# A change to a kernel

A Trainium2 kernel in Tile. Each change is traced through the code before it is run; then its result is given, and at the end why.

## The inputs

From the reference program:

~~~python
D_MODEL = 1024
BATCH = 1
SEQ = 1024
DEPTH = 1
CHUNK = 64
Q_BLOCK = 128
SB_HEADS = 8
SB_HEAD_DIM = 64
SB_WIDTH = SB_HEADS * SB_HEAD_DIM
GLA_HEADS = 4
GLA_KEY_WIDTH = D_MODEL // 2
GLA_VALUE_WIDTH = D_MODEL
GLA_DK = GLA_KEY_WIDTH // GLA_HEADS
GLA_DV = GLA_VALUE_WIDTH // GLA_HEADS
GLA_GATE_RANK = 16
GLA_GATE_TAU = 16.0
D_FF = 4 * D_MODEL
EPS = 1e-6
SPLIT_SIZES = (SB_WIDTH, SB_WIDTH, SB_WIDTH,
               GLA_KEY_WIDTH, GLA_KEY_WIDTH, GLA_VALUE_WIDTH, GLA_VALUE_WIDTH, GLA_GATE_RANK,
               D_MODEL, D_MODEL)
D_IN = 3 * SB_WIDTH + 2 * GLA_KEY_WIDTH + 2 * GLA_VALUE_WIDTH + GLA_GATE_RANK + 2 * D_MODEL
kernel_name = 'hybrid_stickbreak_gla_sqrelu_block'
_drawn_inputs = setup_inputs
def setup_inputs(seed: int = 0) -> dict:
    key = jax.random.key(seed)
    ks = jax.random.split(key, 16)
    f32 = jnp.float32
    def w(k, shape, fan_in):
        return jax.random.normal(k, shape, f32) * (fan_in ** -0.5)
    def gain(k, shape):
        return 1.0 + 0.02 * jax.random.normal(k, shape, f32)
    return {
        'x': jax.random.normal(ks[0], (BATCH, SEQ, D_MODEL), f32),
        'norm_mix': gain(ks[1], (DEPTH, D_MODEL)),
        'w_in': w(ks[2], (DEPTH, D_MODEL, D_IN), D_MODEL),
        'w_gate_up': w(ks[3], (DEPTH, GLA_GATE_RANK, GLA_KEY_WIDTH), GLA_GATE_RANK),
        'b_gate_up': 0.1 * jax.random.normal(ks[4], (DEPTH, GLA_KEY_WIDTH), f32),
        'gla_norm': gain(ks[5], (DEPTH, GLA_DV)),
        'w_proj_sb': w(ks[6], (DEPTH, SB_WIDTH, D_MODEL), SB_WIDTH),
        'w_proj_gla': w(ks[7], (DEPTH, GLA_VALUE_WIDTH, D_MODEL), GLA_VALUE_WIDTH),
        'w_out': w(ks[8], (DEPTH, D_MODEL, D_MODEL), D_MODEL),
        'norm_mlp': gain(ks[9], (DEPTH, D_MODEL)),
        'w_ff1': w(ks[10], (DEPTH, D_MODEL, D_FF), D_MODEL),
        'w_ff2': w(ks[11], (DEPTH, D_FF, D_MODEL), D_FF),
        'norm_final': gain(ks[12], (D_MODEL,)),
    }
def setup_inputs(seed=0):
    import zlib
    import numpy as np
    out = dict(_drawn_inputs(seed))
    spreads = {}
    factors = {'norm_mix': 3.29,
     'b_gate_up': 3.939,
     'gla_norm': 8.0,
     'norm_mlp': 10.855,
     'norm_final': 8.254}
    for name, (base, spread) in spreads.items():
        noise = np.random.default_rng([zlib.crc32(name.encode()), seed]).standard_normal(out[name].shape)
        drawn = base * np.exp(spread * noise) if base else spread * noise
        out[name] = __import__('jax').numpy.asarray(drawn.astype(out[name].dtype))
    for name, factor in factors.items():
        out[name] = (out[name] * factor).astype(out[name].dtype)
    return out
~~~

## The kernel

This version passes the check below. Parts that the changes do not touch are left out, as marked.

~~~python
from contextlib import ExitStack
import concourse.bass as bass
import concourse.tile as tile
from concourse import mybir
from concourse.masks import make_identity
from concourse._compat import with_exitstack
F32 = mybir.dt.float32
F32R = mybir.dt.float32r
I32 = mybir.dt.int32
AF = mybir.ActivationFunctionType
ALU = mybir.AluOpType
PSUM = bass.MemoryType.PSUM
DRAM = bass.MemoryType.DRAM
P = 128
T = 1024
D = 1024
NT = T // P
KT = D // P
HALF = 512
FF = 4096
NF = FF // P
EPS = 1e-6
SB_PAIRS = 4
SB_D = 64
G_HEADS = 4
DV = 256
RANK = 16
TAU = 16.0
LEVELS = (64, 32, 16, 8, 4, 2)
GLA_FILL = (1, 1, 0, 1, 1, 0, 1, 3)
VG_AHEAD = 1
VG_START = 2
MASK_AFTER = 4
WG_AFTER = 2
SB_GATES = (3, 2, 3)
SB_FILL = ((0, 1, 3, 2, 1, 2, 0, 1), (0, 1, 3, 1, 1, 1, 1, 1), (0, 1, 2, 2, 1, 2, 1, 1), (0, 2, 2, 2, 3, 1, 1, 1))
SBQ, SBK, SBV = 0, 512, 1024
GQ, GK, GV, GO, GL = 1536, 2048, 2560, 3584, 4608
GATE_A, GATE_B = 4624, 5648
@with_exitstack
def hybrid_block_kernel(ctx, tc, x, norm_mix, w_in, w_gate_up, b_gate_up, gla_norm, w_proj_sb, w_proj_gla,
# ... lines 42 to 45 left out
    w_out, w_ff1, w_ff2 = w_out[0], w_ff1[0], w_ff2[0]
    const = ctx.enter_context(tc.tile_pool(name="const", bufs=1))
    wp = ctx.enter_context(tc.tile_pool(name="wp", bufs=2))
    dram = ctx.enter_context(tc.tile_pool(name="dram", bufs=1, space=DRAM))
    small = ctx.enter_context(tc.tile_pool(name="small", bufs=4))
    nc.scalar.preload_act_table_set("natural_log_exp_and_others")
    ident = const.tile([P, P], F32, name="ident")
    make_identity(nc, ident)
    mhalf = const.tile([P, 1], F32, name="mhalf")
    nc.vector.memset(mhalf, -0.5)
    one = const.tile([P, 1], F32, name="one")
    nc.vector.memset(one, 1.0)
    mix_b = dram.tile([KT, P, T], F32, name="mix_b")
    gate_a = dram.tile([KT, P, T], F32, name="gate_a")
    gate_b = dram.tile([KT, P, T], F32, name="gate_b")
    o_gla = dram.tile([KT, P, T], F32, name="o_gla")
    def split_sb(hi, lo, src, hi_eng, lo_eng=nc.vector):
        if hi_eng is nc.scalar:
            nc.scalar.copy(out=hi, in_=src)
        else:
            hi_eng.tensor_copy(out=hi, in_=src)
        lo_eng.tensor_tensor(out=lo, in0=src, in1=hi.bitcast(F32), op=ALU.subtract)
    def load_w(shape, pieces, pool=None, tag="w", lo_eng=nc.vector, bufs=2):
        pool = pool or wp
        raw = wp.tile(shape, F32, tag="raw", name="raw", bufs=2)
        for dst, src in pieces(raw):
            nc.sync.dma_start(out=dst, in_=src)
        hi = pool.tile(shape, F32R, tag=tag + "hi", name="whi", bufs=bufs)
        lo = pool.tile(shape, F32R, tag=tag + "lo", name="wlo", bufs=bufs)
        split_sb(hi, lo, raw, nc.scalar, lo_eng)
        return hi, lo
    def load_cols(w, c0, nk=KT):
        return load_w([P, nk, P], lambda r: [(r, w[:, c0:c0 + P].rearrange("(k p) c -> p k c", p=P))])
    def load_nat(w, c0, pool=None, tag="w", lo_eng=nc.vector):
        return [load_w([P, 4, DV], lambda r: [(r, w[kh * 512:(kh + 1) * 512, c0:c0 + DV].rearrange("(k p) c -> p k c", p=P))],
                       pool=pool, tag=tag, lo_eng=lo_eng)
                for kh in range(2)]
    rstd_ins = []
    def rstd_of(ss, n):
        ms = small.tile([P, 1], F32, tag="ms", name="ms")
        if n == 1:
            nc.vector.tensor_scalar(out=ms, in0=ss, scalar1=EPS, scalar2=None, op0=ALU.add)
        else:
            nc.vector.scalar_tensor_tensor(out=ms, in0=ss[:, 0:1], scalar=EPS, in1=ss[:, 1:2], op0=ALU.add, op1=ALU.add)
        r = small.tile([P, 1], F32, tag="rstd", name="rstd")
        rstd_ins.append(nc.gpsimd.tensor_tensor(out=r, in0=ms, in1=mhalf, op=ALU.pow).ins)
        return r
    def square_sum(out, in_, ss, n):
        return nc.scalar.activation(out=out, in_=in_, func=AF.Square, scale=float(n) ** -0.5, accum_out=ss).ins
    def mm3(ps, sh, sl, mh, ml, first, last):
        nc.tensor.matmul(ps, lhsT=sh, rhs=mh, start=first, stop=False)
        nc.tensor.matmul(ps, lhsT=sh, rhs=ml, start=False, stop=False)
        nc.tensor.matmul(ps, lhsT=sl, rhs=mh, start=False, stop=last)
    big = ctx.enter_context(tc.tile_pool(name="big", bufs=1))
    def big_tiles(shape, name):
        return [tuple(big.tile(shape, F32R, tag=f"big_{t}{i}", name=f"{name}_{t}{i}") for t in ("hi", "lo")) for i in range(2)]
    ht = big_tiles([P, KT, HALF], "ht")
    ps_fill = ctx.enter_context(tc.tile_pool(name="ps_fill", bufs=2, space=PSUM))
    ps_stack = ExitStack()
    ps = ps_stack.enter_context(tc.tile_pool(name="ps", bufs=1, space=PSUM))
    def bank(shape, tag, bufs=1, name="bank"):
        return ps.tile(shape, F32, tag=tag, name=name, bufs=bufs)
    def transpose_hl(src, dst, tags, bufs=1):
        for kg in range(2):
            pt = (ps_fill if tags[kg] == "fill" else ps).tile([P, 4, P], F32, tag=tags[kg], name="pt", bufs=bufs)
            for j in range(4):
                nc.tensor.transpose(pt[:, j, :], src[kg][:, j * P:(j + 1) * P], ident)
            hi, lo = dst(kg)
            nc.scalar.copy(out=hi, in_=pt)
            nc.vector.tensor_tensor(out=lo, in0=pt, in1=hi.bitcast(F32), op=ALU.subtract)
    def proj_t(w, half):
        whi, wlo = w
        acc = ps_fill.tile([P, HALF], F32, tag="fill", name="mmt")
        hh, hl = ht[half]
        for k in range(KT):
            mm3(acc, whi[:, k, :], wlo[:, k, :], hh[:, k, :], hl[:, k, :], k == 0, k == KT - 1)
        return acc
    def proj_n(w, tt, n, ring="mm"):
        if ring == "fill":
            acc = ps_fill.tile([P, n], F32, tag="fill", name="mmn")
        else:
            acc = bank([P, n], "mm", 2, "mmn")
        sl = slice(tt % 4 * P, (tt % 4 + 1) * P)
        hh, hl = ht[tt // 4]
        per = KT // len(w)
        for k in range(KT):
            whi, wlo = w[k // per]
            mm3(acc, hh[:, k, sl], hl[:, k, sl], whi[:, k % per, :], wlo[:, k % per, :], k == 0, k == KT - 1)
        return acc
    stage = ctx.enter_context(tc.tile_pool(name="stage", bufs=2))
    fillers = []
    def fill(n=1):
        for _ in range(min(n, len(fillers))):
            fillers.pop(0)()
    def queue_unit(load, halves):
        w = []
        def half_unit(i):
            if not w:
                w.append(load())
            halves(w[0], i)
        for i in range(2):
            fillers.append(lambda i=i: half_unit(i))
    def queue_gate(c0, dst):
        def halves(w, half):
            acc = proj_t(w, half)
            raw = stage.tile([P, HALF], F32, tag="gate", name="gate", bufs=2)
            nc.scalar.copy(out=raw, in_=acc)
            nc.sync.dma_start(out=dst[:, half * HALF:(half + 1) * HALF], in_=raw)
        queue_unit(lambda: load_cols(w_in, c0), halves)
    gates = [(GATE_B + ct * P, gate_b[ct]) for ct in range(KT)] + [(GATE_A + ct * P, gate_a[ct]) for ct in range(KT)]
    gla_stack = ExitStack()
    gc = gla_stack.enter_context(tc.tile_pool(name="gc", bufs=1))
    gw = gla_stack.enter_context(tc.tile_pool(name="gw", bufs=1))
    NLEV = 7
    glow = gc.tile([96, T], F32R, name="glow")
# ... lines 161 to 164 left out
    def load_x(tt):
        halves = []
        for j in range(2):
            xt = gw.tile([P, HALF], F32, tag="lev", name="xt", bufs=NLEV)
            nc.sync.dma_start(out=xt, in_=x[tt * P:(tt + 1) * P, j * HALF:(j + 1) * HALF])
            halves.append(xt)
        x_tiles.append(halves)
    def norm_in(tt):
        halves = x_tiles[tt]
        ss = small.tile([P, 2], F32, tag="ss2", name="ss2")
        for j in range(2):
            junk = gw.tile([P, HALF], F32, tag="tmp", name="junk", bufs=2)
# ... lines 177 to 182 left out
        sl = slice(tt % 4 * P, (tt % 4 + 1) * P)
        hh, hl = ht[tt // 4]
        transpose_hl(halves, lambda kg: (hh[:, kg * 4:kg * 4 + 4, sl], hl[:, kg * 4:kg * 4 + 4, sl]),
                     (("sc", "tr"), ("st", "o"))[tt % 2])
    def load_vo(h, j, lo_eng=nc.vector):
        def pieces(r):
            rows = slice(2 * j * P, 2 * (j + 1) * P)
            return [(r[:, :, i * DV:(i + 1) * DV], w_in[rows, c0 + h * DV:c0 + (h + 1) * DV].rearrange("(k p) c -> p k c", p=P))
                    for i, c0 in enumerate((GV, GO))]
        return load_w([P, 2, 2 * DV], pieces, pool=gw, tag="wvo", lo_eng=lo_eng, bufs=4)
    load_x(0)
    for j in range(2):
        g = gw.tile([P, HALF], F32, tag="cs", name="g_mix", bufs=2)
# ... lines 196 to 201 left out
    for tt in range(1, NT):
# ... lines 203 to 205 left out
        if tt in (1, 2):
            vo.append(load_vo(0, tt + 1, nc.gpsimd))
    with tc.issue_after(norm_ins["act"][WG_AFTER]):
        bias_g = gc.tile([P, G_HEADS], F32, name="bias_g")
        nc.scalar.dma_start(out=bias_g, in_=b_gate_up[0].rearrange("(h p) -> p h", p=P))
        gain = gc.tile([P, 2], F32, name="gain")
        nc.scalar.dma_start(out=gain, in_=gla_norm[0].rearrange("(j p) -> p j", p=P))
        wg_raw = gw.tile([96, 512], F32, tag="lev", name="wg_raw", bufs=NLEV)
# ... lines 214 to 216 left out
    with tc.issue_after(norm_ins["dve"][WG_AFTER]):
        wg = gc.tile([96, 512], F32R, name="wg")
# ... lines 219 to 221 left out
    with tc.issue_after(rstd_ins[MASK_AFTER]):
        for H in (32, 16, 8, 4, 2, 1):
            nb = 64 // H
            mf = gw.tile([P, nb, H], F32, tag="on", name="mf", bufs=2)
# ... lines 226 to 230 left out
            mi = gc.tile([P, nb, H], I32, name=f"mask{H}")
            nc.vector.tensor_copy(out=mi, in_=mf)
            masks[H] = mi
        ones = gc.tile([P, P], F32R, name="ones")
        nc.gpsimd.memset(ones.bitcast(F32), 1.0)
    keep = gc.tile([P, 4, P], F32, name="keep")
    nc.gpsimd.memset(keep, 1.0)
    nc.gpsimd.memset(keep[:, :, 0:1], 0.0)
    wl_raw = gw.tile([P, KT, RANK], F32, tag="on", name="wl_raw", bufs=2)
    nc.scalar.dma_start(out=wl_raw, in_=w_in[:, GL:GL + RANK].rearrange("(k p) c -> p k c", p=P))
    wl = gw.tile([P, KT, 48], F32R, tag="lev", name="wl", bufs=NLEV)
    nc.gpsimd.memset(wl.bitcast(F32), 0.0)
    split_sb(wl[:, :, 0:RANK], wl[:, :, 32:48], wl_raw, nc.vector)
    def queue_gla_qk(h):
        res = [[None, None], [None, None]]
        def q_half(w, half):
            q1 = gw.tile([P, 4, 192], F32, tag="q1", name="q1", bufs=2)
            acc = proj_t(w, half)
            nc.scalar.mul(out=q1[:, :, 64:192], in_=acc.rearrange("p (c t) -> p c t", t=P), mul=float(P) ** -0.5)
            res[half][0] = q1
        def k_half(w, half):
            kT = gw.tile([P, 4, P], F32, tag="kT", name="kT", bufs=2)
            acc = proj_t(w, half)
            nc.scalar.copy(out=flat(kT), in_=acc)
            res[half][1] = kT
# ... lines 256 to 260 left out
    def flat(ap):
        return ap.rearrange("p c t -> p (c t)")
    def gla_pre(h, half, q1, kT):
        qv = q1[:, :, 64:192]
        cs = gw.tile([P, 4, P], F32, tag="cs", name="cs", bufs=2)
# ... lines 266 to 268 left out
        ab = gw.tile([P, HALF], F32, tag="tmp", name="ab", bufs=2)
# ... lines 270 to 272 left out
        la = gw.tile([P, HALF], F32, tag="la", name="la", bufs=1)
# ... lines 274 to 276 left out
        def fac(out, in_):
            nc.scalar.activation(out=out, in_=in_, func=AF.Exp, scale=1.0 / TAU)
# ... lines 279 to 283 left out
        e0 = gw.tile([P, 4, P], F32, tag="tmp", name="e0", bufs=2)
        fac(e0, cs)
        dec = gw.tile([P, 4], F32, tag="dec", name="dec", bufs=2)
        nc.vector.tensor_copy(out=dec, in_=e0[:, :, P - 1])
        nc.vector.tensor_tensor(out=e0, in0=e0, in1=qv, op=ALU.mult)
        qh_hi = gw.tile([P, 4, P], F32R, tag="qhh", name="qh_hi", bufs=1)
        qh_lo = gw.tile([P, 4, P], F32R, tag="qhl", name="qh_lo", bufs=1)
        split_sb(qh_hi, qh_lo, e0, nc.scalar)
        kh = gw.tile([P, 4, P], F32, tag="tmp", name="kh", bufs=2)
# ... lines 293 to 295 left out
        kt_hi = gw.tile([P, 4, P], F32R, tag="kth", name="kt_hi", bufs=1)
        kt_lo = gw.tile([P, 4, P], F32R, tag="ktl", name="kt_lo", bufs=1)
        pt = bank([P, 4, P], "tr", 1, "ptk")
        for j in range(4):
            nc.tensor.transpose(pt[:, j, :], kh[:, j, :], ident)
        nc.scalar.copy(out=kt_hi, in_=pt)
        nc.vector.tensor_tensor(out=kt_lo, in0=pt, in1=kt_hi.bitcast(F32), op=ALU.subtract)
        lev = {}
        for H in LEVELS:
            L = gw.tile([P, 4, P], F32, tag="lev", name=f"lev{H}", bufs=NLEV)
            def blk(ap):
                return ap.rearrange("p c (b two i) -> p c b two i", two=2, i=H)
            def side(ap, r):
                return blk(ap)[:, :, :, r, :]
            def merged(ap, r):
                return flat(ap).rearrange("p (b two i) -> p b two i", two=2, i=H)[:, :, r, :]
# ... lines 312 to 319 left out
        near_hi = gw.tile([P, 4, 192], F32R, tag="nrh", name="near_hi", bufs=1)
        near_lo = gw.tile([P, 4, 192], F32R, tag="nrl", name="near_lo", bufs=1)
# ... lines 322 to 324 left out
    def gla_vg(c, w):
        both = proj_n(w, c, 2 * DV)
        acc, psg = both[:, 0:DV], both[:, DV:2 * DV]
        v_hi = gw.tile([P, DV], F32R, tag="vhi", name="v_hi", bufs=3)
        v_lo = gw.tile([P, DV], F32R, tag="vlo", name="v_lo", bufs=3)
        nc.scalar.copy(out=v_hi, in_=acc)
        nc.vector.tensor_tensor(out=v_lo, in0=acc, in1=v_hi.bitcast(F32), op=ALU.subtract)
        sg = gw.tile([P, DV], F32, tag="silu", name="sg", bufs=3)
# ... lines 333 to 339 left out
    def gla_core(h, c, pre, vg):
# ... lines 341 to 353 left out
        sT = gw.tile([P, P], F32, tag="sT", name="sT", bufs=2)
        nc.vector.tensor_tensor(out=sT, in0=sc[:, 384:512], in1=ident, op=ALU.mult)
        nc.scalar.copy(out=sT[0:64, 64:128], in_=p64)
# ... lines 357 to 360 left out
        s_hi = gw.tile([P, P], F32R, tag="shi", name="s_hi", bufs=2)
        s_lo = gw.tile([P, P], F32R, tag="slo", name="s_lo", bufs=2)
# ... lines 363 to 368 left out
        if c < NT - 1:
            mm3(pk, kt_hi[:, j, :], kt_lo[:, j, :], v_hi, v_lo, True, True)
            sn = gw.tile([P, DV], F32, tag="state", name="sn", bufs=2)
# ... lines 372 to 376 left out
            n_hi = gw.tile([P, DV], F32R, tag="sthi", name="n_hi", bufs=2)
            n_lo = gw.tile([P, DV], F32R, tag="stlo", name="n_lo", bufs=2)
            split_sb(n_hi, n_lo, sn, nc.scalar)
            carry["state"] = (sn, n_hi, n_lo)
        on = gw.tile([P, DV], F32, tag="on", name="on", bufs=2)
        ss = small.tile([P, 1], F32, tag="ss", name="ss")
# ... lines 383 to 387 left out
        pt = carry["pt"]
        for d in range(2):
            nc.tensor.transpose(pt[:, d, c % 2, :], on[:, d * P:(d + 1) * P], ident)
        if c % 2 == 1:
            ot = gw.tile([P, 2, 256], F32, tag="ot", name="ot", bufs=2)
# ... lines 393 to 400 left out
    for half in range(2):
        sl = slice(half * HALF, (half + 1) * HALF)
        acc = bank([P, HALF], "mm", 2, "pgl")
# ... lines 404 to 406 left out
        gl = gw.tile([P, HALF], F32, tag="la", name="gl", bufs=1)
        nc.scalar.copy(out=gl[0:RANK, :], in_=acc[32:48, :])
        nc.vector.tensor_tensor(out=gl[0:RANK, :], in0=acc[0:RANK, :], in1=gl[0:RANK, :], op=ALU.add)
        nc.scalar.copy(out=glow[0:RANK, sl], in_=gl[0:RANK, :])
        nc.scalar.copy(out=glow[32:32 + RANK, sl], in_=gl[0:RANK, :])
# ... lines 412 to 442 left out
    xlow = ctx.enter_context(tc.tile_pool(name="xlow", bufs=1))
    o_sb = [xlow.tile([P, T], F32, tag=f"x{p}", name=f"o_sb{p}") for p in range(SB_PAIRS)]
    sb_stack = ExitStack()
    sp = sb_stack.enter_context(tc.tile_pool(name="sp", bufs=1))
    ps = sb_stack.enter_context(tc.tile_pool(name="ps_sb", bufs=1, space=PSUM))
    rows = (slice(0, 64), slice(64, 128))
    def queue_sb_values(g, res):
        w = []
        def value(tt):
            if not w:
                w.append(load_nat(w_in, SBV + g * DV))
            acc = proj_n(w[0], tt, DV, "fill")
            v2 = sp.tile([P, 4, 2, SB_D], F32R, tag="v2", name="v2", bufs=10)
            src = acc.rearrange("p (h d) -> p h d", d=SB_D)
            nc.scalar.copy(out=v2[:, :, 0, :], in_=src)
            nc.vector.tensor_tensor(out=v2[:, :, 1, :], in0=src, in1=v2[:, :, 0, :].bitcast(F32), op=ALU.subtract)
            res.insert(0, v2)
        return [lambda tt=tt: (value(tt + 1), value(tt)) for tt in range(NT - 2, -1, -2)]
    def queue_sb_qk(p):
        qs, ks, kl = [], [], []
        def q_half(w, half):
            if not qs:
                qs.extend(sp.tile([P, T], F32R, tag=f"qs{e}", name="qs", bufs=2) for e in range(2))
            sl = slice(half * HALF, (half + 1) * HALF)
            acc = proj_t(w, half)
            for e in range(2):
                me, other = rows[e], rows[1 - e]
                nc.scalar.copy(out=qs[e][me, sl], in_=acc[me, :])
                nc.vector.tensor_tensor(out=qs[e][other, sl], in0=acc[me, :], in1=qs[e][me, sl].bitcast(F32),
                                        op=ALU.subtract)
        def k_half(w, half):
            if not ks:
                ks.extend(sp.tile([P, T], F32R, tag=f"ks{e}", name="ks", bufs=2) for e in range(2))
                kl.extend(sp.tile([P, T], F32R, tag=f"kl{e}", name="kl", bufs=2) for e in range(2))
# ... lines 477 to 489 left out
    def sb_step(p, tp, e, qk, vs):
# ... lines 491 to 494 left out
        for i in range(2):
# ... lines 496 to 498 left out
            beta = sp.tile([P, width], F32, tag=f"beta{i}", name="beta", bufs=2)
            fail = sp.tile([P, width], F32, tag=f"fail{i}", name="fail", bufs=1)
# ... lines 501 to 518 left out
        for j0 in range(0, nblk, 2):
            pt = bank([P, 2, 2, P], "tr", 2, "ptw")
            w_hi = sp.tile([P, 2, 2, P], F32R, tag="w_hi", name="w_hi", bufs=2)
            w_lo = sp.tile([P, 2, 2, P], F32R, tag="w_lo", name="w_lo", bufs=2)
# ... lines 523 to 541 left out
        me, other = rows[e], rows[1 - e]
        nc.scalar.copy(out=oraw[me, :], in_=po[other, :])
        nc.vector.tensor_tensor(out=oraw[me, :], in0=po[me, :], in1=oraw[me, :], op=ALU.add)
    def sb_core(p, qk, vs, n_must):
        steps = [(tp, e) for tp in reversed(range(NT // 2)) for e in range(2)]
        given = 0
        for (tp, e), n in zip(steps, SB_FILL[p]):
            sb_step(p, tp, e, qk, vs)
            fill(n)
            given += n
        fill(n_must - given)
# ... lines 553 to 556 left out
    left = gates[n_gate:]
    for p in range(SB_PAIRS - 1):
        tail = fillers[:]
# ... lines 560 to 574 left out
    def load_b(half):
        bt.append(tuple(big.tile([P, KT, HALF], F32R, tag=f"big_{t}{half}", name=f"bt_{t}{half}") for t in ("hi", "lo")))
        for k in range(0, KT, 2):
            raw = wp.tile([P, 2, HALF], F32, tag="raw", name="raw", bufs=2)
            nc.sync.dma_start(out=raw, in_=o_gla[k:k + 2, :, half * HALF:(half + 1) * HALF].rearrange("k p t -> p k t"))
            split_sb(bt[half][0][:, k:k + 2, :], bt[half][1][:, k:k + 2, :], raw, nc.scalar)
    def queue_b(ct):
        def halves(w, half):
# ... lines 583 to 585 left out
            sg = stage.tile([P, HALF], F32, tag="gate", name="sg", bufs=2)
            nc.sync.dma_start(out=sg, in_=gate_b[ct][:, sl])
            nc.scalar.activation(out=sg, in_=sg, func=AF.Sigmoid)
            acc = ps_fill.tile([P, HALF], F32, tag="fill", name="pb")
# ... lines 590 to 603 left out
    ps = ctx.enter_context(tc.tile_pool(name="ps2", bufs=1, space=PSUM))
    xp = ctx.enter_context(tc.tile_pool(name="xp", bufs=1))
    wo_stack = ExitStack()
    wo_pool = wo_stack.enter_context(tc.tile_pool(name="wo_pool", bufs=1))
    wo = []
    def load_wo(pool, k):
        raw = wp.tile([P, D], F32, tag="raw", name="raw", bufs=2)
        load = nc.sync.dma_start(out=raw, in_=w_out[k * P:(k + 1) * P, :]).ins
        hi, lo = (pool.tile([P, D], F32R, name=f"wo_{t}{k}") for t in ("hi", "lo"))
        split_sb(hi, lo, raw, nc.scalar)
        wo.append((hi, lo))
        return load
    mixt = big_tiles([P, 4, KT, P], "mixt")
    with tc.tile_pool(name="ap", bufs=1) as ap:
        oa_hi = ap.tile([P, SB_PAIRS, T], F32R, name="oa_hi")
        oa_lo = ap.tile([P, SB_PAIRS, T], F32R, name="oa_lo")
# ... lines 620 to 624 left out
        for ct in range(KT):
# ... lines 626 to 628 left out
            for half in range(2):
                sl = slice(half * HALF, (half + 1) * HALF)
                ma = ap.tile([P, HALF], F32, tag="ma", name="ma", bufs=3)
                mb = ap.tile([P, HALF], F32, tag="mb", name="mb", bufs=3)
# ... lines 633 to 643 left out
    x2 = [xlow.tile([P, D], F32, tag=f"x{tt}", name=f"x2_{tt}") for tt in range(4)]
    x2 += [xp.tile([P, D], F32, name=f"x2_{tt}") for tt in range(4, NT)]
    col_halves = (slice(0, HALF), slice(HALF, D))
    def add_half(tt, ch, acc, dst, sums):
        sl = col_halves[ch]
        nc.vector.tensor_tensor(out=x2[tt][:, sl], in0=acc, in1=x2[tt][:, sl], op=ALU.add)
        if sums is not None:
            square_sum(dst, x2[tt][:, sl], sums[:, ch:ch + 1], D)
    with tc.tile_pool(name="op", bufs=1) as op_:
        for k in range(4, KT):
            last_load = load_wo(op_, k)
        g_row = xp.tile([P, D], F32, tag="grow", name="g_mlp", bufs=1)
        with tc.issue_after(last_load):
            for tt in range(NT):
                nc.sync.dma_start(out=x2[tt], in_=x[tt * P:(tt + 1) * P, :])
            nc.sync.dma_start(out=g_row, in_=norm_mlp[0].partition_broadcast(P))
        hns = []
        for t2 in range(NT // 2):
            accs = []
            todo = [(tt, ch) for tt in (2 * t2, 2 * t2 + 1) for ch in range(2)]
            for tt, ch in todo:
                accs.append(bank([P, HALF], "mm", 4, "pw"))
            order = [(k, i) for k in range(KT) for i in range(4)] if t2 == 0 else [(k, i) for i in range(4) for k in range(KT)]
            for k, i in order:
                tt, ch = todo[i]
                mh, ml = mixt[tt // 4]
                sl = slice(ch * HALF, (ch + 1) * HALF)
                mm3(accs[i], mh[:, tt % 4, k, :], ml[:, tt % 4, k, :], wo[k][0][:, sl], wo[k][1][:, sl], k == 0, k == KT - 1)
            for tt in (2 * t2, 2 * t2 + 1):
                hn = op_.tile([P, D], F32, tag="hn", name="hn", bufs=3)
                sums = small.tile([P, 2], F32, tag="ss2", name="sums")
                for ch in range(2):
                    add_half(tt, ch, accs[(tt % 2) * 2 + ch], hn[:, col_halves[ch]], sums)
                r = rstd_of(sums, 2)
                for sl in col_halves:
                    nc.vector.scalar_tensor_tensor(out=hn[:, sl], in0=x2[tt][:, sl], scalar=r, in1=g_row[:, sl],
                                                   op0=ALU.mult, op1=ALU.mult)
                hns.append(hn)
            if t2 == 1:
                h2t = big_tiles([P, 4, KT, P], "h2t")
            for tt in {0: (), 1: (0, 1, 2, 3), 2: (4, 5), 3: (6, 7)}[t2]:
                hh, hl = h2t[tt // 4]
                transpose_hl((hns[tt][:, :HALF], hns[tt][:, HALF:]), lambda kg: (hh[:, tt % 4, kg * 4:kg * 4 + 4, :], hl[:, tt % 4, kg * 4:kg * 4 + 4, :]),
                             ("tr", "fill"), 2)
    wo_stack.close()
    g_fin = xp.tile([P, D], F32, tag="grow", name="g_fin", bufs=1)
    nc.sync.dma_start(out=g_fin, in_=norm_final.partition_broadcast(P))
    GRP = 2
    with tc.tile_pool(name="fp", bufs=1) as fp:
        for g in range(NF // GRP):
            hid, w2 = [], []
            for u in range(GRP):
                f = g * GRP + u
                whi, wlo = load_cols(w_ff1, f * P)
                hh_, hl_ = (fp.tile([P, T], F32R, tag=t, name=t, bufs=3) for t in ("hd_hi", "hd_lo"))
                for half in range(2):
                    sl = slice(half * HALF, (half + 1) * HALF)
                    acc = bank([P, HALF], "mm", 4, "p1")
                    th, tl = h2t[half]
                    for k in range(KT):
                        mm3(acc, whi[:, k, :], wlo[:, k, :], th[:, :, k, :], tl[:, :, k, :], k == 0, k == KT - 1)
                    rl = fp.tile([P, HALF], F32, tag="rl", name="rl", bufs=2)
                    nc.scalar.activation(out=rl, in_=acc, func=AF.Relu)
                    nc.vector.scalar_tensor_tensor(out=rl, in0=acc, scalar=0.0, in1=rl, op0=ALU.max, op1=ALU.mult)
                    split_sb(hh_[:, sl], hl_[:, sl], rl, nc.scalar)
                hid.append((hh_, hl_))
                raw = wp.tile([P, D], F32, tag="raw", name="raw", bufs=2)
                nc.sync.dma_start(out=raw, in_=w_ff2[f * P:(f + 1) * P, :])
                hi = fp.tile([P, D], F32R, tag="w2hi", name="w2hi", bufs=3)
                lo = fp.tile([P, D], F32R, tag="w2lo", name="w2lo", bufs=3)
                split_sb(hi, lo, raw, nc.scalar)
                w2.append((hi, lo))
            final = g == NF // GRP - 1
            for tt in range(NT):
                tsl = slice(tt * P, (tt + 1) * P)
                fin = sums = None
                if final:
                    fin = wp.tile([P, D], F32, tag=("raw", "whi", "wlo")[tt % 3], name="fin", bufs=2)
                    sums = small.tile([P, 2], F32, tag="ss2", name="sums")
                for ch, sl in enumerate(col_halves):
                    acc = bank([P, HALF], "mm", 4, "p2")
                    for u in range(GRP):
                        mm3(acc, hid[u][0][:, tsl], hid[u][1][:, tsl], w2[u][0][:, sl], w2[u][1][:, sl],
                            u == 0, u == GRP - 1)
                    add_half(tt, ch, acc, acc, sums)
                    if final:
                        eng = nc.gpsimd if ch == 0 and tt < NT - 1 else nc.vector
                        eng.tensor_tensor(out=fin[:, sl], in0=x2[tt][:, sl], in1=g_fin[:, sl], op=ALU.mult)
                if final:
                    r = rstd_of(sums, 2)
                    c0, c1 = col_halves
                    nc.scalar.mul(out=fin[:, c0], in_=fin[:, c0], mul=r)
                    nc.sync.dma_start(out=out[tsl, c0], in_=fin[:, c0])
                    nc.vector.tensor_scalar(out=fin[:, c1], in0=fin[:, c1], scalar1=r, scalar2=None, op0=ALU.mult)
                    nc.scalar.dma_start(out=out[tsl, c1], in_=fin[:, c1])
_INS = ['x', 'norm_mix', 'w_in', 'w_gate_up', 'b_gate_up', 'gla_norm', 'w_proj_sb', 'w_proj_gla', 'w_out',
        'norm_mlp', 'w_ff1', 'w_ff2', 'norm_final']
_OUTS = [((1, 1024, 1024), 'float32')]
def kernel(**inputs):
# ... lines 743 to 749 left out
    for name in _INS:
        a = _np.ascontiguousarray(inputs[name])
        arrays[f"in_{name}_dram"] = a
        args.append(nc.dram_tensor(f"in_{name}_dram", a.shape, _mybir.dt.from_np(a.dtype), kind="ExternalInput").ap())
    for i, (shape, dtype) in enumerate(_OUTS):
        dt = _mybir.dt.from_np(_np.dtype(dtype))
        args.append(nc.dram_tensor(f"out_{i}_dram", shape, dt, kind="ExternalOutput").ap())
# ... lines 757 to 761 left out
~~~

## The check

Each version is built for the chip and then run in the instruction-level simulator with its race detector on. The run must end, and the outputs must be finite and agree with the reference within bounds. A version can fail by a data race, a semaphore race, a deadlock, NaN or inf, wrong values, a read of memory that it has not written, or a refusal by the build. The simulator fills memory that was never written with NaN and refuses most reads of bytes that still belong to an earlier tile. Tile gives a tile its slot at its first write; tiles of one tag take their slots in the order in which the code first writes them, while other ready work may be reordered; a deadlock over slots is found when the kernel is built.

## Change 1, to the kernel above

~~~diff
--- before.py
+++ after.py
@@ -59,6 +59,7 @@
     gate_a = dram.tile([KT, P, T], F32, name="gate_a")
     gate_b = dram.tile([KT, P, T], F32, name="gate_b")
     o_gla = dram.tile([KT, P, T], F32, name="o_gla")
+    x2_d = [dram.tile([P, D], F32, name=f"x2_d{tt}") for tt in range(NT)]
     def split_sb(hi, lo, src, hi_eng, lo_eng=nc.vector):
         if hi_eng is nc.scalar:
             nc.scalar.copy(out=hi, in_=src)
@@ -440,7 +441,8 @@
     fill(len(fillers))
     gla_stack.close()
     ps_stack.close()
-    xlow = ctx.enter_context(tc.tile_pool(name="xlow", bufs=1))
+    low_stack = ExitStack()
+    xlow = low_stack.enter_context(tc.tile_pool(name="xlow", bufs=1))
     o_sb = [xlow.tile([P, T], F32, tag=f"x{p}", name=f"o_sb{p}") for p in range(SB_PAIRS)]
     sb_stack = ExitStack()
     sp = sb_stack.enter_context(tc.tile_pool(name="sp", bufs=1))
@@ -602,9 +604,8 @@
     sb_core(SB_PAIRS - 1, qk, vals[1], 0)
     sb_stack.close()
     ps = ctx.enter_context(tc.tile_pool(name="ps2", bufs=1, space=PSUM))
-    xp = ctx.enter_context(tc.tile_pool(name="xp", bufs=1))
     wo_stack = ExitStack()
-    wo_pool = wo_stack.enter_context(tc.tile_pool(name="wo_pool", bufs=1))
+    wo_pool = wo_stack.enter_context(tc.tile_pool(name="wo_pool", bufs=1, side="right"))
     wo = []
     def load_wo(pool, k):
         raw = wp.tile([P, D], F32, tag="raw", name="raw", bufs=2)
@@ -641,101 +642,318 @@
                 hi, lo = (m[:, :, ct, :] for m in mixt[half])
                 m3 = ma.rearrange("p (a t) -> p a t", t=P)
                 split_sb(hi, lo, m3, nc.scalar)
-    x2 = [xlow.tile([P, D], F32, tag=f"x{tt}", name=f"x2_{tt}") for tt in range(4)]
-    x2 += [xp.tile([P, D], F32, name=f"x2_{tt}") for tt in range(4, NT)]
+    x2 = []
     col_halves = (slice(0, HALF), slice(HALF, D))
-    def add_half(tt, ch, acc, dst, sums):
-        sl = col_halves[ch]
-        nc.vector.tensor_tensor(out=x2[tt][:, sl], in0=acc, in1=x2[tt][:, sl], op=ALU.add)
-        if sums is not None:
-            square_sum(dst, x2[tt][:, sl], sums[:, ch:ch + 1], D)
-    with tc.tile_pool(name="op", bufs=1) as op_:
-        for k in range(4, KT):
-            last_load = load_wo(op_, k)
-        g_row = xp.tile([P, D], F32, tag="grow", name="g_mlp", bufs=1)
-        with tc.issue_after(last_load):
-            for tt in range(NT):
-                nc.sync.dma_start(out=x2[tt], in_=x[tt * P:(tt + 1) * P, :])
-            nc.sync.dma_start(out=g_row, in_=norm_mlp[0].partition_broadcast(P))
-        hns = []
-        for t2 in range(NT // 2):
-            accs = []
-            todo = [(tt, ch) for tt in (2 * t2, 2 * t2 + 1) for ch in range(2)]
-            for tt, ch in todo:
-                accs.append(bank([P, HALF], "mm", 4, "pw"))
-            order = [(k, i) for k in range(KT) for i in range(4)] if t2 == 0 else [(k, i) for i in range(4) for k in range(KT)]
-            for k, i in order:
-                tt, ch = todo[i]
-                mh, ml = mixt[tt // 4]
-                sl = slice(ch * HALF, (ch + 1) * HALF)
-                mm3(accs[i], mh[:, tt % 4, k, :], ml[:, tt % 4, k, :], wo[k][0][:, sl], wo[k][1][:, sl], k == 0, k == KT - 1)
-            for tt in (2 * t2, 2 * t2 + 1):
-                hn = op_.tile([P, D], F32, tag="hn", name="hn", bufs=3)
-                sums = small.tile([P, 2], F32, tag="ss2", name="sums")
-                for ch in range(2):
-                    add_half(tt, ch, accs[(tt % 2) * 2 + ch], hn[:, col_halves[ch]], sums)
-                r = rstd_of(sums, 2)
-                for sl in col_halves:
-                    nc.vector.scalar_tensor_tensor(out=hn[:, sl], in0=x2[tt][:, sl], scalar=r, in1=g_row[:, sl],
-                                                   op0=ALU.mult, op1=ALU.mult)
-                hns.append(hn)
-            if t2 == 1:
-                h2t = big_tiles([P, 4, KT, P], "h2t")
-            for tt in {0: (), 1: (0, 1, 2, 3), 2: (4, 5), 3: (6, 7)}[t2]:
-                hh, hl = h2t[tt // 4]
-                transpose_hl((hns[tt][:, :HALF], hns[tt][:, HALF:]), lambda kg: (hh[:, tt % 4, kg * 4:kg * 4 + 4, :], hl[:, tt % 4, kg * 4:kg * 4 + 4, :]),
-                             ("tr", "fill"), 2)
+    c_lo, c_hi = col_halves
+    def load_x2(tt):
+        x2.append(xlow.tile([P, D], F32, tag=f"x{tt % 4}", name=f"x2_{tt}"))
+        return nc.sync.dma_start(out=x2[tt], in_=x[tt * P:(tt + 1) * P, :])
+    def load_g(src):
+        g = []
+        for sl in col_halves:
+            g.append(stage.tile([P, HALF], F32, tag="gate", name="g_row", bufs=2))
+            nc.sync.dma_start(out=g[-1], in_=src[sl].partition_broadcast(P))
+        return g
+    def add(out, in0, in1, eng=nc.vector):
+        eng.tensor_tensor(out=out, in0=in0, in1=in1, op=ALU.add)
+    def sub(out, in0, in1, eng=nc.vector):
+        eng.tensor_tensor(out=out, in0=in0, in1=in1, op=ALU.subtract)
+    def bank4(n, name):
+        pool = ps_fill if n % 2 else ps
+        return pool.tile([P, HALF], F32, tag="fill" if n % 2 else "tr", name=name, bufs=2)
+    hp_stack = ExitStack()
+    hp = hp_stack.enter_context(tc.tile_pool(name="hp", bufs=1))
+    wo_pool = wo_stack.enter_context(tc.tile_pool(name="wo_pool2", bufs=1, side="right"))
+    for k in range(4, KT):
+        last_load = load_wo(wo_pool, k)
+    with tc.issue_after(last_load):
+        for tt in range(4):
+            load_x2(tt)
+        g_mlp = load_g(norm_mlp[0])
+    hns = []
+    parts = []
+    for t2 in range(NT // 2):
+        accs = []
+        todo = [(tt, ch) for tt in (2 * t2, 2 * t2 + 1) for ch in range(2)]
+        for tt, ch in todo:
+            accs.append(bank([P, HALF], "mm", 4, "pw"))
+        order = [(k, i) for k in range(KT) for i in range(4)] if t2 == 0 else [(k, i) for i in range(4) for k in range(KT)]
+        for k, i in order:
+            tt, ch = todo[i]
+            mh, ml = mixt[tt // 4]
+            sl = col_halves[ch]
+            mm3(accs[i], mh[:, tt % 4, k, :], ml[:, tt % 4, k, :], wo[k][0][:, sl], wo[k][1][:, sl], k == 0, k == KT - 1)
+        for tt in (2 * t2, 2 * t2 + 1):
+            hn = hp.tile([P, D], F32, tag="hn", name="hn", bufs=6)
+            sums = small.tile([P, 2], F32, tag="ss2", name="sums")
+            for ch, sl in enumerate(col_halves):
+                add(x2[tt][:, sl], accs[(tt % 2) * 2 + ch], x2[tt][:, sl])
+                square_sum(hn[:, sl], x2[tt][:, sl], sums[:, ch:ch + 1], D)
+            nc.sync.dma_start(out=x2_d[tt], in_=x2[tt])
+            r = rstd_of(sums, 2)
+            for ch, sl in enumerate(col_halves):
+                nc.vector.scalar_tensor_tensor(out=hn[:, sl], in0=x2[tt][:, sl], scalar=r, in1=g_mlp[ch],
+                                               op0=ALU.mult, op1=ALU.mult)
+            hns.append(hn)
+            if tt < 4:
+                load_x2(tt + 4)
+        if t2 == 1:
+            ha, hb = (big.tile([P, 4, KT, P], F32R, tag=f"big_{t}0", name=f"h2t_{t}") for t in ("hi", "lo"))
+            for tt in range(4):
+                transpose_hl((hns[tt][:, c_lo], hns[tt][:, c_hi]),
+                             lambda kg: (ha[:, tt, kg * 4:kg * 4 + 4, :], hb[:, tt, kg * 4:kg * 4 + 4, :]), ("tr", "fill"), 2)
+        for tt in range(2 * t2, 2 * t2 + 2):
+            if tt < 4:
+                continue
+            h0, h1 = hns[tt - 4], hns[tt]
+            st = hp.tile([P, D], F32, tag="st", name="st", bufs=2)
+            add(st[:, c_lo], h1[:, c_lo], h1[:, c_hi])
+            sub(st[:, c_hi], st[:, c_lo], h0[:, c_lo])
+            sub(h0[:, c_lo], h0[:, c_lo], h1[:, c_lo], nc.gpsimd)
+            sub(h0[:, c_hi], h0[:, c_hi], st[:, c_hi])
+            parts.append((st[:, c_hi], h0[:, c_lo], st[:, c_lo], h1[:, c_hi], h0[:, c_hi]))
     wo_stack.close()
-    g_fin = xp.tile([P, D], F32, tag="grow", name="g_fin", bufs=1)
-    nc.sync.dma_start(out=g_fin, in_=norm_final.partition_broadcast(P))
-    GRP = 2
-    with tc.tile_pool(name="fp", bufs=1) as fp:
-        for g in range(NF // GRP):
-            hid, w2 = [], []
-            for u in range(GRP):
-                f = g * GRP + u
-                whi, wlo = load_cols(w_ff1, f * P)
-                hh_, hl_ = (fp.tile([P, T], F32R, tag=t, name=t, bufs=3) for t in ("hd_hi", "hd_lo"))
-                for half in range(2):
-                    sl = slice(half * HALF, (half + 1) * HALF)
-                    acc = bank([P, HALF], "mm", 4, "p1")
-                    th, tl = h2t[half]
-                    for k in range(KT):
-                        mm3(acc, whi[:, k, :], wlo[:, k, :], th[:, :, k, :], tl[:, :, k, :], k == 0, k == KT - 1)
-                    rl = fp.tile([P, HALF], F32, tag="rl", name="rl", bufs=2)
-                    nc.scalar.activation(out=rl, in_=acc, func=AF.Relu)
-                    nc.vector.scalar_tensor_tensor(out=rl, in0=acc, scalar=0.0, in1=rl, op0=ALU.max, op1=ALU.mult)
-                    split_sb(hh_[:, sl], hl_[:, sl], rl, nc.scalar)
-                hid.append((hh_, hl_))
-                raw = wp.tile([P, D], F32, tag="raw", name="raw", bufs=2)
-                nc.sync.dma_start(out=raw, in_=w_ff2[f * P:(f + 1) * P, :])
-                hi = fp.tile([P, D], F32R, tag="w2hi", name="w2hi", bufs=3)
-                lo = fp.tile([P, D], F32R, tag="w2lo", name="w2lo", bufs=3)
+    sop_stack = ExitStack()
+    sop = sop_stack.enter_context(tc.tile_pool(name="sop", bufs=1, side="right"))
+    sbig = [big.tile([P, 2, 4, 4, P], F32R, tag=f"big_{t}1", name=f"s_{t}") for t in ("hi", "lo")]
+    s_ops = [tuple(b[:, i] for b in sbig) for i in range(2)]
+    s_ops += [tuple(sop.tile([P, 4, 4, P], F32R, name=f"s_{t}{i}") for t in ("hi", "lo")) for i in range(2, 5)]
+    n_tr = 0
+    def transpose_parts(js):
+        nonlocal n_tr
+        for j in js:
+            for o in range(5):
+                pt = bank4(n_tr, "pt").rearrange("p (k c) -> p k c", c=P)
+                n_tr += 1
+                for k in range(4):
+                    nc.tensor.transpose(pt[:, k, :], parts[j][o][:, k * P:(k + 1) * P], ident)
+                hi, lo = (t[:, j] for t in s_ops[o])
+                nc.scalar.copy(out=hi, in_=pt)
+                sub(lo, pt, hi.bitcast(F32))
+    def op_k(o):
+        if o == "A11":
+            return lambda k: (ha[:, :, k, :], hb[:, :, k, :])
+        if o == "A12":
+            return lambda k: (ha[:, :, 4 + k, :], hb[:, :, 4 + k, :])
+        return lambda k: tuple(t[:, :, k, :] for t in s_ops[("S2", "S3", "S1", "A22", "S4").index(o)])
+    n_pr = 0
+    def product(w, o):
+        nonlocal n_pr, n_tr
+        if n_pr % 2:
+            acc = bank4(n_tr, "pq")
+            n_tr += 1
+        else:
+            acc = bank([P, HALF], "mm", 4, "pq")
+        n_pr += 1
+        mv = op_k(o)
+        for k in range(4):
+            mh, ml = mv(k)
+            mm3(acc, w[0][:, k, :], w[1][:, k, :], mh, ml, k == 0, k == 3)
+        return acc
+    pools2 = [wp]
+    n_st = [0, 0]
+    def ring(shape, dtype, kind):
+        i = kind == "raw"
+        pool = pools2[n_st[i] % len(pools2)]
+        if kind != "whi":
+            n_st[i] += 1
+        return pool.tile(shape, dtype, tag=kind, name=kind, bufs=2)
+    def pair(srcs):
+        whi = ring([P, 2, 4, P], F32R, "whi")
+        wlo = ring([P, 2, 4, P], F32R, "wlo")
+        if srcs[0].shape[1] == 2:
+            split_sb(whi, wlo, srcs[0], nc.scalar)
+        else:
+            for i, src in enumerate(srcs):
+                split_sb(whi[:, i], wlo[:, i], src, nc.scalar)
+        return [(whi[:, i], wlo[:, i]) for i in range(2)]
+    aops = {o: dram.tile([NF // 2, P, HALF], F32, name=f"aop_{o}") for o in ("A11", "A12", "A22", "S1", "S2", "S3", "S4")}
+    def ff1(g):
+        raw = []
+        for kh in range(2):
+            raw.append(ring([P, 4, 2 * P], F32, "raw"))
+            nc.sync.dma_start(out=raw[kh], in_=w_ff1[kh * HALF:(kh + 1) * HALF, g * 2 * P:(g + 1) * 2 * P]
+                              .rearrange("(k p) c -> p k c", p=P))
+        b11, b12 = raw[0][:, :, :P], raw[0][:, :, P:]
+        b21, b22 = raw[1][:, :, :P], raw[1][:, :, P:]
+        def temp(tag, pool, shape=(P, HALF)):
+            return pool.tile(list(shape), F32, tag=tag, name=tag, bufs=2 if pool is not sop else 1)
+        def relu_sq(c):
+            nc.vector.scalar_tensor_tensor(out=c, in0=c, scalar=0.0, in1=c, op0=ALU.max, op1=ALU.mult)
+        def store(o, c):
+            nc.sync.dma_start(out=aops[o][g], in_=c)
+        w11, w21 = pair((b11, b21))
+        ta = temp("ta", sop, (P, 2, 4, P))
+        sub(ta[:, 1], b12, b11, nc.gpsimd)
+        sub(ta[:, 0], b22, ta[:, 1], nc.gpsimd)
+        t2_, t1_ = pair((ta,))
+        tb = temp("tb", sop, (P, 2, 4, P))
+        sub(tb[:, 0], b22, b12, nc.gpsimd)
+        sub(tb[:, 1], b21, ta[:, 0], nc.gpsimd)
+        p1 = temp("p1", sop)
+        nc.scalar.copy(out=p1, in_=product(w11, "A11"))
+        if g == 0:
+            transpose_parts((0, 1, 2))
+            pa = product(w21, "A12")
+            transpose_parts((3,))
+            hp_stack.close()
+            low_stack.close()
+            pools2.append(ctx.enter_context(tc.tile_pool(name="s2", bufs=1)))
+            fp_stack = ExitStack()
+            pools.append(fp_stack.enter_context(tc.tile_pool(name="fp", bufs=1)))
+            pools.append(fp_stack)
+        fp = pools[0]
+        u2 = temp("u2", sop)
+        add(u2, product(t2_, "S2"), p1)
+        if g:
+            pa = product(w21, "A12")
+        a11 = temp("a11", fp)
+        add(a11, pa, p1)
+        relu_sq(a11)
+        store("A11", a11)
+        pc = product(t1_, "S1")
+        p5 = temp("p5", sop)
+        nc.scalar.copy(out=p5, in_=pc)
+        add(p5, p5, u2, nc.gpsimd)
+        t3_, t4_ = pair((tb,))
+        u3 = temp("u3", sop)
+        add(u3, product(t3_, "S3"), u2)
+        a22 = temp("a22", fp)
+        add(a22, pc, u3)
+        relu_sq(a22)
+        store("A22", a22)
+        w22 = pair((b22,))[0]
+        a21 = temp("a21", fp)
+        add(a21, product(t4_, "A22"), u3)
+        relu_sq(a21)
+        s1 = temp("s1", fp)
+        add(s1, a21, a22, nc.gpsimd)
+        store("S1", s1)
+        sub(a21, a11, a21, nc.gpsimd)
+        store("S3", a21)
+        s2 = temp("s2", fp)
+        sub(s2, s1, a11, nc.gpsimd)
+        store("S2", s2)
+        a12 = temp("a12", fp)
+        add(a12, product(w22, "S4"), p5)
+        relu_sq(a12)
+        store("A12", a12)
+        s4 = temp("s4", fp)
+        sub(s4, a12, s2, nc.gpsimd)
+        store("S4", s4)
+    pools = []
+    for g in range(NF // 2):
+        ff1(g)
+    pools[1].close()
+    sop_stack.close()
+    r3_stack = ctx.enter_context(tc.tile_pool(name="r3", bufs=1, side="right"))
+    xf = ctx.enter_context(tc.tile_pool(name="xf", bufs=1))
+    def resident(name, pool, tags):
+        return [pool.tile([P, 8, HALF], F32, tag=t, name=f"{name}{i}") for i, t in enumerate(tags)]
+    def load_b(out, kk, dd, k):
+        f = 2 * k + kk
+        nc.sync.dma_start(out=out, in_=w_ff2[f * P:(f + 1) * P, col_halves[dd]])
+    NK = NF // 2
+    TAIL = 3
+    n_ring = 0
+    def product2(n, o, b_of, tail=False):
+        nonlocal n_ring
+        accs = [bank([P, HALF], "mm", 4, "pp") if n % 2 == 0 else bank4(i, "pp") for i in range(4)]
+        held = []
+        for k in range(NK):
+            pool = pools2[n_ring % 2]
+            n_ring += 1
+            raw = pool.tile([P, 2, HALF], F32, tag="raw", name="raw", bufs=2)
+            nc.sync.dma_start(out=raw[:, 0], in_=aops[o][k])
+            b = b_of(k, raw[:, 1])
+            hi = pool.tile([P, 2, HALF], F32R, tag="whi", name="whi", bufs=2)
+            lo = pool.tile([P, 2, HALF], F32R, tag="wlo", name="wlo", bufs=2)
+            if b is None:
                 split_sb(hi, lo, raw, nc.scalar)
-                w2.append((hi, lo))
-            final = g == NF // GRP - 1
-            for tt in range(NT):
-                tsl = slice(tt * P, (tt + 1) * P)
-                fin = sums = None
-                if final:
-                    fin = wp.tile([P, D], F32, tag=("raw", "whi", "wlo")[tt % 3], name="fin", bufs=2)
-                    sums = small.tile([P, 2], F32, tag="ss2", name="sums")
-                for ch, sl in enumerate(col_halves):
-                    acc = bank([P, HALF], "mm", 4, "p2")
-                    for u in range(GRP):
-                        mm3(acc, hid[u][0][:, tsl], hid[u][1][:, tsl], w2[u][0][:, sl], w2[u][1][:, sl],
-                            u == 0, u == GRP - 1)
-                    add_half(tt, ch, acc, acc, sums)
-                    if final:
-                        eng = nc.gpsimd if ch == 0 and tt < NT - 1 else nc.vector
-                        eng.tensor_tensor(out=fin[:, sl], in0=x2[tt][:, sl], in1=g_fin[:, sl], op=ALU.mult)
-                if final:
-                    r = rstd_of(sums, 2)
-                    c0, c1 = col_halves
-                    nc.scalar.mul(out=fin[:, c0], in_=fin[:, c0], mul=r)
-                    nc.sync.dma_start(out=out[tsl, c0], in_=fin[:, c0])
-                    nc.vector.tensor_scalar(out=fin[:, c1], in0=fin[:, c1], scalar1=r, scalar2=None, op0=ALU.mult)
-                    nc.scalar.dma_start(out=out[tsl, c1], in_=fin[:, c1])
+            else:
+                split_sb(hi[:, 0], lo[:, 0], raw[:, 0], nc.scalar)
+                split_sb(hi[:, 1], lo[:, 1], b, nc.scalar)
+            held.append((k, hi, lo))
+            if tail and NK - TAIL <= k < NK - 1:
+                continue
+            for i in range(4):
+                for kk, hi, lo in held:
+                    sl = slice(i * P, (i + 1) * P)
+                    mm3(accs[i], hi[:, 0, sl], lo[:, 0, sl], hi[:, 1], lo[:, 1], kk == 0, kk == NK - 1)
+            held = []
+        return accs
+    def streamed(kk, dd):
+        return lambda k, raw: load_b(raw, kk, dd, k)
+    r1 = resident("r1", big, ("big_hi0", "big_lo0"))
+    r2 = resident("r2", big, ("big_hi1", "big_lo1"))
+    r3 = resident("r3", r3_stack, ("r3a", "r3b"))
+    def at(r, k):
+        return r[k // 8][:, k % 8]
+    def b11(k, raw):
+        load_b(at(r1, k), 0, 0, k)
+        return at(r1, k)
+    def t1(k, raw):
+        load_b(at(r2, k), 0, 1, k)
+        sub(at(r1, k), at(r2, k), at(r1, k), nc.gpsimd)
+        return at(r1, k)
+    def t2(k, raw):
+        load_b(at(r3, k), 1, 1, k)
+        sub(at(r1, k), at(r3, k), at(r1, k), nc.gpsimd)
+        return at(r1, k)
+    def t3(k, raw):
+        sub(at(r2, k), at(r3, k), at(r2, k), nc.gpsimd)
+        return at(r2, k)
+    def t4(k, raw):
+        load_b(raw, 1, 0, k)
+        sub(at(r1, k), raw, at(r1, k), nc.gpsimd)
+        return at(r1, k)
+    u, v = (xf.tile([P, 4, HALF], F32, name=t) for t in ("u", "v"))
+    x3 = [xf.tile([P, 4, D], F32, name=f"x3_{i}") for i in range(2)]
+    p2 = product2(0, "A12", streamed(1, 0))
+    for tt in range(NT):
+        nc.sync.dma_start(out=x3[tt // 4][:, tt % 4, :], in_=x2_d[tt])
+    g_fin = load_g(norm_final)
+    for i in range(4):
+        add(x3[0][:, i, c_lo], p2[i], x3[0][:, i, c_lo])
+    p1 = product2(1, "A11", b11)
+    for i in range(4):
+        nc.scalar.copy(out=u[:, i], in_=p1[i])
+        add(x3[0][:, i, c_lo], p1[i], x3[0][:, i, c_lo])
+    p5 = product2(2, "S1", t1)
+    for i in range(4):
+        nc.scalar.copy(out=v[:, i], in_=p5[i])
+        add(x3[0][:, i, c_hi], p5[i], x3[0][:, i, c_hi])
+        add(x3[1][:, i, c_hi], v[:, i], x3[1][:, i, c_hi], nc.gpsimd)
+    p6 = product2(3, "S2", t2)
+    for i in range(4):
+        add(u[:, i], p6[i], u[:, i])
+        add(x3[0][:, i, c_hi], u[:, i], x3[0][:, i, c_hi], nc.gpsimd)
+    p7 = product2(4, "S3", t3)
+    for i in range(4):
+        add(u[:, i], p7[i], u[:, i])
+        for sl in col_halves:
+            add(x3[1][:, i, sl], u[:, i], x3[1][:, i, sl], nc.gpsimd)
+    def finish(tt, acc, ch):
+        xt = x3[tt // 4][:, tt % 4, :]
+        tsl = slice(tt * P, (tt + 1) * P)
+        sums = small.tile([P, 2], F32, tag="ss2", name="sums")
+        now, other = col_halves[ch], col_halves[1 - ch]
+        square_sum(v[:, tt % 4], xt[:, other], sums[:, 0:1], D)
+        nc.gpsimd.tensor_tensor(out=xt[:, other], in0=xt[:, other], in1=g_fin[1 - ch], op=ALU.mult)
+        add(xt[:, now], acc, xt[:, now])
+        square_sum(acc, xt[:, now], sums[:, 1:2], D)
+        nc.vector.tensor_tensor(out=xt[:, now], in0=xt[:, now], in1=g_fin[ch], op=ALU.mult)
+        r = rstd_of(sums, 2)
+        nc.scalar.mul(out=xt[:, other], in_=xt[:, other], mul=r)
+        nc.sync.dma_start(out=out[tsl, other], in_=xt[:, other])
+        nc.vector.tensor_scalar(out=xt[:, now], in0=xt[:, now], scalar1=r, scalar2=None, op0=ALU.mult)
+        nc.scalar.dma_start(out=out[tsl, now], in_=xt[:, now])
+    p4 = product2(5, "A22", t4)
+    for i in range(4):
+        finish(4 + i, p4[i], 0)
+    p3 = product2(6, "S4", lambda k, raw: at(r3, k), tail=True)
+    for i in range(4):
+        finish(i, p3[i], 1)
 _INS = ['x', 'norm_mix', 'w_in', 'w_gate_up', 'b_gate_up', 'gla_norm', 'w_proj_sb', 'w_proj_gla', 'w_out',
         'norm_mlp', 'w_ff1', 'w_ff2', 'norm_final']
 _OUTS = [((1, 1024, 1024), 'float32')]
~~~

### Trace

1. Hunks in order.
 - DRAM tiles `x2_d` are added, eight of [P, D].
 - `xlow` moves to `low_stack`; `xp` goes; `wo_pool` moves to the right side.
 - `x2` cycles tags x0..x3, and `g_mlp`/`g_fin` use `stage` tag gate.
 - `hp` (hn bufs 6, st bufs 2) and `wo_pool2` are new.
 - The output projection also forms seven-product block sums in `parts`.
 - `sop` goes on the right, with `sbig` in big_hi1/big_lo1.
 - `ff1` runs 16 trips and stores seven operands in `aops`; pools `s2` and `fp` open inside trip 0.
 - `r3`, `xf` and `product2` replace the second FF layer; `finish` writes the output.

2. Algebra of ff1. `parts` is (S2, S3, S1, A22, S4), with S1=A21+A22, S2=S1-A11, S3=A11-A21, S4=A12-S2. That matches the index tuple in `op_k`. `ta[:, 1]`=B12-B11, `ta[:, 0]`=B22-T1, `tb[:, 0]`=B22-B12, `tb[:, 1]`=B21-T2, which is minus T4. Hence `add(a21, product(t4_, "A22"), u3)` has the right sign. a11=P1+P2, a22=U3+P5, a12=P3+P5+U2. `relu_sq` gives max(c,0)*c. Values agree.

3. Algebra of the second layer. r1 holds B11, then B12-B11, then B22-T1, then B21-T2. r2 holds B12, then B22-B12; r3 holds B22. Block C11 gets p2 and p1. C12 gets p5, u=P1+P6, and p3 in `finish(i, p3[i], 1)`. C21 gets u3 and p4; C22 gets p5 and u3. Each `b_of` that returns None has loaded raw[:, 1] itself. Where it returns an AP, only raw[:, 0] is split, so the unwritten half is never read. In the tail, k=13 and 14 are held and k=15 flushes three entries; `kk == NK - 1` closes each bank. Sound.

4. Does hn with 6 slots starve? hns[6] needs a slot held by one of hns[0] to hns[5], which `transpose_parts` reads later in the code. The j=0 transposes read st0, hns[0] and hns[4] only. Their target big_hi1 needs the t2=3 matmuls, which need `accs` freed by `add(x2[tt]...)`, and those adds do not touch hn. So j=0 is ready while hns[6] waits. It frees hns[0], hns[4] and st0, so hns[6] and st2 get slots; j=1 does the same for the last pair. Tags tr and fill keep code order. No cycle.

5. PSUM. mm 4 + tr 2 + fill 2 = 8 banks. In trip 0, `pa` is product 1 and takes bank4(15), tag fill. Transposes 16..20 use tr and the other fill slot, so they go on. `pa` waits for `a11` in fp, whose region needs hn and st released. Those need the transposes, not `pa`. `product2` alternates mm with two tr and two fill banks. Each accumulation has its own bank, so no zero region is shared. Closed.

6. Operand legality. GpSimd operands are ta, tb, p5, u2, s1, u, v and x3, all SBUF; p5 is copied by `nc.scalar.copy` before its GpSimd add. VectorE takes one PSUM input per add, as the Trainium skill's PSUM page requires. `square_sum(acc, ...)` writes fp32 to PSUM. Legal.

7. Weight rings. In trip 0 the pairs w11 and ta go to wp, then tb goes to wp (2 % 2) and b22 to s2. tb's slot is w11's, already read by A11 and A12. In trip 1 they alternate wp, s2, wp, s2 without a held pair in the way. `pair((b22,))` leaves half 1 unwritten, and only [0] is used.

8. DRAM hand-over. `x2_d[tt]` is stored after both adds and loaded before the p2 adds; `aops[o][g]` is written in all 16 trips before `product2` reads it. Tile tracks both. x2_4 takes x2_0's slot after the store and the hn product have read it.

9. Space in the projection phase, bytes per partition.
 - const: ident 512 + mhalf 32 + one 32 = 576.
 - small: tags ms, rstd, ss, ss2 at 4 x 32 = 512.
 - wp: 3 tags x 2 x 4096 = 24576.
 - big: 4 x 16384 = 65536.
 - stage: 4096.
 - Base: 95296.
 Adding xlow 16384, hp 24576+8192, and `wo` at 8 x 8192 = 65536 (taking k<4 as loaded in the left-out lines) gives 209984. The old xlow, xp, wo and op come to the same sum. Fits.

10. Space in ff1 after `pools.append(...)` in trip 0.
 - sop is still open: six s tiles of 8192 = 49152, ta and tb 8192, p1/u2/p5/u3 8192, total 65536.
 - s2: raw, whi, wlo, 2 x 4096 each = 24576.
 - fp: a11, a22, a21, s1, s2, a12, s4 are seven tags. `bufs=2 if pool is not sop else 1` gives 2 x 2048 each = 28672.
 - Sum: 95296 + 65536 + 24576 + 28672 = 214080.
 The Trainium skill's SBUF page gives 224 - 16, about 208 KiB, that is 212992. The sum is 1088 bytes over. At trip 0 s2+fp is 53248, where the closed xlow+hp was 49152.

11. Is the 208 KiB bound contradicted by the passing code? Printed SB-phase tiles are xlow 16384; v2 20480; qs, ks, kl 49152; w_hi/w_lo 8192; beta and fail about 23040 if widths reach 896 and 1024 (the width line is left out in sb_step). With the base this gives 212544, under the bound. The printed GLA tiles total about 212160. Neither passes 212992, so the bound stands, though left-out lines could hold more.

12. Could the overrun disappear? `sop_stack.close()` comes after all 16 trips, and big, wp and stage stay open, so every term coexists. Last phase: 95296 + s2 24576 + r3 32768 + xf 49152 = 201792, which fits.

13. Forecast. Algebra, slots, banks and hand-overs close. The single finding is the ff1 phase at 214080 bytes against 212992, met when the kernel is built and independent of schedule. The margin is small and the bound is given as approximate, so some doubt remains. The expected outcome is a refusal for lack of SBUF space.

Verdict before the run: the build refuses it (chance of passing: 35 in 100).

### Result

The version was refused by the build.

~~~text
ValueError: Not enough space for pool "fp" with 28 kb per partition, max_allocated=0 in MemoryType.SB. There was 26.78125 kb per partition left
  Pool allocated at kernel.py:803
  line 976, in kernel: hybrid_block_kernel(tc, *args)
~~~

## Trying a fix

Step 10 found it: the 28 kb refused is its 28672-byte `fp`; 26.78125 kb, or 27424 bytes, was left, so the shortage is 1248. The repair must drop one 2048-byte slot; `s4`, last written and only stored, loses least.

~~~diff
--- before.py
+++ after.py
@@ -778,5 +778,5 @@
         b21, b22 = raw[1][:, :, :P], raw[1][:, :, P:]
         def temp(tag, pool, shape=(P, HALF)):
-            return pool.tile(list(shape), F32, tag=tag, name=tag, bufs=2 if pool is not sop else 1)
+            return pool.tile(list(shape), F32, tag=tag, name=tag, bufs=1 if pool is sop or tag == "s4" else 2)
         def relu_sq(c):
             nc.vector.scalar_tensor_tensor(out=c, in0=c, scalar=0.0, in1=c, op0=ALU.max, op1=ALU.mult)
~~~

`fp` becomes six tags of 4096 plus one of 2048, 26624 bytes or 26 kb, which leaves 800 bytes free. The `s4` of one trip now waits for the previous trip's store to read the slot; that store depends on nothing later, so no cycle arises. The last phase, at 201792 bytes, still fits. The refusal may have hidden a slot deadlock around `hn` or `pa`, or a numerical miss from the seven-product sums, which keeps the chance below certainty. Chance of passing: 77 in 100.

The patched version passed the check.

The patched version passed, so dropping one buffer cured the refusal for the check; it was not run on a chip. Neither the slot deadlock nor the numerical miss that the forecast feared appeared. What is given up is overlap between one trip's store of `s4` and the next trip's write. "must drop one 2048-byte slot" is too strict: writing `s4` in place into `a12` after `store("A12", a12)` would also make room, untested.

## Why change 1 failed

The rule is that all pools open together must fit in one SBUF partition, whose usable size the Trainium skill's SBUF page puts at about 208 KiB; the build applies it. Before the change `fp` opened with only `xlow` and `xp` above the base of step 9, after `wo_stack.close()`: 95296 + 36864 + 53248 = 185408 bytes. No `sop` or `s2` stood beside it.

On a chip. The build refuses this version, so no program exists and nothing reaches a chip.

The trace in hindsight. The forecast was right, and step 10 decided it. Its "1088 bytes over" is false; the message gives 1248. Its terms other than `fp` sum to 185408, and adding the 27424 left gives 212832, which is 160 below the 212992 used; the message does not say where the 160 went. Step 6's list of GpSimd operands is incomplete: it omits, among others, `h0` and `h1` in the projection, `a11`, `a21`, `a22`, `a12`, `s2` and `s4` in `ff1`, and `r1`, `r2`, `r3` and `g_fin` later. These are SBUF tiles too, so its conclusion stands. Step 11 used assumed widths for beta and fail, and step 9 took k<4 of `wo` from left-out lines. The sums of steps 9, 11 and 12 recount correctly and stay under 212832. The patched version passed, which bears out the conclusions of steps 4 and 5 that no slot or bank cycle arises, and of steps 2 and 3 on the algebra.

To carry over. When a change adds, enlarges or moves pools, add up every coexisting pool in bytes per partition at each point where a pool opens, counting for each tag its largest tile times its buffers. Any overrun, however small, makes the build refuse the kernel.
